# Synchronisation of the dt projection between TensorE and VectorE in the mixer's decay stage

A Trainium2 kernel in raw Bass, reviewed for correctness before it was run.

## The reference

~~~python
import math
import jax, jax.numpy as jnp
from jax import lax
import numpy as np
D_MODEL = 1024
BATCH = 1
SEQ = 512
DEPTH = 1
CHUNK = 64
N_META = 16
N_PAD = CHUNK - N_META
EPS = 1e-6
SSD_EXPAND = 2
SSD_D_INNER = SSD_EXPAND * D_MODEL
SSD_HEAD_DIM = 64
SSD_N_HEADS = SSD_D_INNER // SSD_HEAD_DIM
SSD_N_GROUPS = 8
SSD_HEADS_PER_GROUP = SSD_N_HEADS // SSD_N_GROUPS
SSD_D_STATE = 128
SSD_CONV_W = 4
SSD_CONV_DIM = SSD_D_INNER + 2 * SSD_N_GROUPS * SSD_D_STATE
SC_WIDTH = D_MODEL
SC_CONV_W = 3
N_BRANCH = 2
PEER_HEADS = 8
PEER_N_KEYS = 128
PEER_N_EXPERTS = PEER_N_KEYS * PEER_N_KEYS
PEER_D_KEY = 256
PEER_HALF = PEER_D_KEY // 2
PEER_TOPK = 16
PEER_BLOCK = CHUNK
PROJ_SIZES = (
    SSD_D_INNER,
    SSD_D_INNER,
    SSD_N_GROUPS * SSD_D_STATE,
    SSD_N_GROUPS * SSD_D_STATE,
    SSD_N_HEADS,
    SC_WIDTH,
    SC_WIDTH,
    SC_WIDTH,
    N_BRANCH * D_MODEL,
)
PROJ_TOTAL = sum(PROJ_SIZES)
def rmsnorm(x, g):
    xf = x.astype(jnp.float32)
    y = xf * lax.rsqrt(jnp.mean(xf * xf, axis=-1, keepdims=True) + EPS)
    return (y * g).astype(x.dtype)
def group_rmsnorm(y, g, groups):
    shp = y.shape
    yg = y.reshape(shp[:-1] + (groups, shp[-1] // groups)).astype(jnp.float32)
    yg = yg * lax.rsqrt(jnp.mean(yg * yg, axis=-1, keepdims=True) + EPS)
    return yg.reshape(shp) * g
def causal_dwconv(x, w):
    K = w.shape[-1]
    L = x.shape[1]
    xp = jnp.pad(x, ((0, 0), (K - 1, 0), (0, 0)))
    y = xp[:, 0:L, :] * w[:, 0]
    for k in range(1, K):
        y = y + xp[:, k:k + L, :] * w[:, k]
    return y
def ssd_chunked_scan(xdt, adt, bm, cm):
    b, L = xdt.shape[:2]
    nc = L // CHUNK
    def to_chunks(t):
        return jnp.moveaxis(t.reshape((b, nc, CHUNK) + t.shape[2:]), 1, 0)
    causal = jnp.tril(jnp.ones((CHUNK, CHUNK), dtype=bool))[None, :, :, None, None]
    def step(state, inp):
        xc, ac, bc, cc = inp
        acum = jnp.cumsum(ac.astype(jnp.float32), axis=1)
        seg = acum[:, :, None] - acum[:, None, :]
        decay = jnp.exp(jnp.where(causal, seg, -jnp.inf))
        cb = jnp.einsum('blgn,bsgn->blsg', cc, bc).astype(jnp.float32)
        y_diag = jnp.einsum('blsgr,bsgrp->blgrp', cb[..., None] * decay, xc)
        y_off = jnp.einsum('blgn,bgrpn->blgrp', cc, state) * jnp.exp(acum)[..., None]
        to_end = jnp.exp(acum[:, -1:] - acum)
        new_state = (state * jnp.exp(acum[:, -1])[..., None, None]
                     + jnp.einsum('blgn,blgr,blgrp->bgrpn', bc, to_end, xc))
        return new_state, y_diag + y_off
    state0 = jnp.zeros((b, SSD_N_GROUPS, SSD_HEADS_PER_GROUP, SSD_HEAD_DIM, SSD_D_STATE), jnp.float32)
    _, y = lax.scan(step, state0, (to_chunks(xdt), to_chunks(adt), to_chunks(bm), to_chunks(cm)))
    return jnp.moveaxis(y, 0, 1).reshape((b, L) + xdt.shape[2:])
def ssd_branch(z, xs, bs, cs, dt, valid, conv_w, conv_b, dt_bias, a_log, d_skip, norm_g, w_out):
    b, L, _ = xs.shape
    xbc = jnp.concatenate([xs, bs, cs], axis=-1)
    xbc = jax.nn.silu(causal_dwconv(xbc, conv_w) + conv_b) * valid
    xs = xbc[..., :SSD_D_INNER]
    bs = xbc[..., SSD_D_INNER:SSD_D_INNER + SSD_N_GROUPS * SSD_D_STATE]
    cs = xbc[..., SSD_D_INNER + SSD_N_GROUPS * SSD_D_STATE:]
    dt = jax.nn.softplus(dt.astype(jnp.float32) + dt_bias)
    a = -jnp.exp(a_log.astype(jnp.float32))
    xh = xs.reshape(b, L, SSD_N_GROUPS, SSD_HEADS_PER_GROUP, SSD_HEAD_DIM)
    dtg = dt.reshape(b, L, SSD_N_GROUPS, SSD_HEADS_PER_GROUP)
    y = ssd_chunked_scan(xh * dtg[..., None],
                         dtg * a.reshape(SSD_N_GROUPS, SSD_HEADS_PER_GROUP),
                         bs.reshape(b, L, SSD_N_GROUPS, SSD_D_STATE),
                         cs.reshape(b, L, SSD_N_GROUPS, SSD_D_STATE))
    y = y + xh * d_skip.reshape(SSD_N_GROUPS, SSD_HEADS_PER_GROUP)[..., None]
    y = y.reshape(b, L, SSD_D_INNER)
    y = group_rmsnorm(y * jax.nn.silu(z.astype(jnp.float32)), norm_g, SSD_N_GROUPS)
    return y.astype(xs.dtype) @ w_out
def shortconv_branch(sb, sc, sx, conv_w, w_out):
    return (sb * causal_dwconv(sc * sx, conv_w)) @ w_out
def peer_ffn(h, w_q, sub_keys, expert_u, expert_v):
    T, D = h.shape
    blocks = h.reshape(T // PEER_BLOCK, PEER_BLOCK, D)
    def one(xb):
        q = (xb @ w_q).reshape(PEER_BLOCK, PEER_HEADS, 2, PEER_HALF)
        s = jnp.einsum('thjd,hjkd->thjk', q, sub_keys).astype(jnp.float32)
        sv, si = lax.top_k(s, PEER_TOPK)
        cand = sv[:, :, 0, :, None] + sv[:, :, 1, None, :]
        cs, ci = lax.top_k(cand.reshape(PEER_BLOCK, PEER_HEADS, PEER_TOPK * PEER_TOPK), PEER_TOPK)
        i1 = jnp.take_along_axis(si[:, :, 0], ci // PEER_TOPK, axis=-1)
        i2 = jnp.take_along_axis(si[:, :, 1], ci % PEER_TOPK, axis=-1)
        eidx = i1 * PEER_N_KEYS + i2
        g = jax.nn.softmax(cs, axis=-1)
        u = expert_u[eidx]
        v = expert_v[eidx]
        act = jax.nn.gelu(jnp.einsum('td,thkd->thk', xb, u).astype(jnp.float32), approximate=False)
        return jnp.einsum('thk,thkd->td', (g * act).astype(v.dtype), v)
    return lax.map(one, blocks).reshape(T, D)
def first_inputs(seed: int = 0) -> dict:
    key = jax.random.key(seed)
    ks = jax.random.split(key, 22)
    f32 = jnp.float32
    def nrm(k, shape, scale):
        return jax.random.normal(k, shape, f32) * scale
    x = nrm(ks[0], (BATCH, SEQ, D_MODEL), 1.0)
    meta_tokens = nrm(ks[1], (N_META, D_MODEL), 1.0)
    ln_mix = 1.0 + nrm(ks[2], (DEPTH, D_MODEL), 0.02)
    w_in = nrm(ks[3], (DEPTH, D_MODEL, PROJ_TOTAL), D_MODEL ** -0.5)
    ssd_conv_w = nrm(ks[4], (DEPTH, SSD_CONV_DIM, SSD_CONV_W), SSD_CONV_W ** -0.5)
    ssd_conv_b = nrm(ks[5], (DEPTH, SSD_CONV_DIM), 0.01)
    dt0 = jnp.exp(jax.random.uniform(ks[6], (DEPTH, SSD_N_HEADS), f32, math.log(1e-3), math.log(1e-1)))
    ssd_dt_bias = dt0 + jnp.log(-jnp.expm1(-dt0))
    ssd_a_log = jnp.log(jax.random.uniform(ks[7], (DEPTH, SSD_N_HEADS), f32, 1.0, 16.0))
    ssd_d = 1.0 + nrm(ks[8], (DEPTH, SSD_N_HEADS), 0.02)
    ssd_norm = 1.0 + nrm(ks[9], (DEPTH, SSD_D_INNER), 0.02)
    ssd_w_out = nrm(ks[10], (DEPTH, SSD_D_INNER, D_MODEL), SSD_D_INNER ** -0.5)
    sc_conv_w = nrm(ks[11], (DEPTH, SC_WIDTH, SC_CONV_W), SC_CONV_W ** -0.5)
    sc_w_out = nrm(ks[12], (DEPTH, SC_WIDTH, D_MODEL), SC_WIDTH ** -0.5)
    w_o = nrm(ks[13], (DEPTH, D_MODEL, D_MODEL), D_MODEL ** -0.5)
    ln_ffn = 1.0 + nrm(ks[14], (DEPTH, D_MODEL), 0.02)
    peer_w_q = nrm(ks[15], (DEPTH, D_MODEL, PEER_HEADS * PEER_D_KEY), D_MODEL ** -0.5)
    peer_sub_keys = nrm(ks[16], (DEPTH, PEER_HEADS, 2, PEER_N_KEYS, PEER_HALF), PEER_HALF ** -0.5)
    peer_u = nrm(ks[17], (DEPTH, PEER_N_EXPERTS, D_MODEL), D_MODEL ** -0.5)
    peer_v = nrm(ks[18], (DEPTH, PEER_N_EXPERTS, D_MODEL), PEER_HEADS ** -0.5)
    ln_final = 1.0 + nrm(ks[19], (D_MODEL,), 0.02)
    return {"x": x, "meta_tokens": meta_tokens, "ln_mix": ln_mix, "w_in": w_in,
            "ssd_conv_w": ssd_conv_w, "ssd_conv_b": ssd_conv_b, "ssd_dt_bias": ssd_dt_bias,
            "ssd_a_log": ssd_a_log, "ssd_d": ssd_d, "ssd_norm": ssd_norm, "ssd_w_out": ssd_w_out,
            "sc_conv_w": sc_conv_w, "sc_w_out": sc_w_out, "w_o": w_o, "ln_ffn": ln_ffn,
            "peer_w_q": peer_w_q, "peer_sub_keys": peer_sub_keys, "peer_u": peer_u,
            "peer_v": peer_v, "ln_final": ln_final}
def first_block(x, meta_tokens, ln_mix, w_in, ssd_conv_w, ssd_conv_b, ssd_dt_bias, ssd_a_log, ssd_d,
              ssd_norm, ssd_w_out, sc_conv_w, sc_w_out, w_o, ln_ffn, peer_w_q, peer_sub_keys,
              peer_u, peer_v, ln_final):
    b = x.shape[0]
    pad = jnp.zeros((b, N_PAD, D_MODEL), x.dtype)
    meta = jnp.broadcast_to(meta_tokens[None].astype(x.dtype), (b, N_META, D_MODEL))
    h = jnp.concatenate([pad, meta, x], axis=1)
    lp = h.shape[1]
    valid = (jnp.arange(lp) >= N_PAD)[None, :, None].astype(x.dtype)
    split_idx = [int(c) for c in np.cumsum(PROJ_SIZES)[:-1]]
    for l in range(DEPTH):
        u = rmsnorm(h, ln_mix[l]) * valid
        proj = u @ w_in[l]
        z, xs, bs, cs, dt, sb, sc, sx, gates = jnp.split(proj, split_idx, axis=-1)
        y_ssd = ssd_branch(z, xs, bs, cs, dt, valid, ssd_conv_w[l], ssd_conv_b[l], ssd_dt_bias[l],
                           ssd_a_log[l], ssd_d[l], ssd_norm[l], ssd_w_out[l])
        y_sc = shortconv_branch(sb, sc, sx, sc_conv_w[l], sc_w_out[l])
        g = jax.nn.sigmoid(gates.astype(jnp.float32))
        merged = (g[..., :D_MODEL] * y_ssd + g[..., D_MODEL:] * y_sc).astype(x.dtype)
        h = h + merged @ w_o[l]
        u = rmsnorm(h, ln_ffn[l]) * valid
        ff = peer_ffn(u.reshape(-1, D_MODEL), peer_w_q[l], peer_sub_keys[l], peer_u[l], peer_v[l])
        h = h + ff.reshape(h.shape).astype(h.dtype)
    out = rmsnorm(h[:, N_PAD + N_META:], ln_final)
    return out
MIX_WIDTH = D_MODEL
ATTN_WIDTH = MIX_WIDTH // 2
N_HEADS = 8
HEAD_DIM = ATTN_WIDTH // N_HEADS
POOL_WIDTH = MIX_WIDTH - ATTN_WIDTH
POOL_WINDOWS = (2, 4, 8, 16)
N_POOL_GROUPS = len(POOL_WINDOWS)
POOL_GROUP = POOL_WIDTH // N_POOL_GROUPS
IN_WIDTH = 3 * ATTN_WIDTH + N_HEADS + POOL_WIDTH
D_FF = -(-(8 * D_MODEL) // (3 * 256)) * 256
Q_BLOCK = 128
def rmsnorm_2(x, g):
    xf = x.astype(jnp.float32)
    y = xf * lax.rsqrt(jnp.mean(xf * xf, axis=-1, keepdims=True) + EPS)
    return (y * g.astype(jnp.float32)).astype(x.dtype)
def forgetting_attention(q, k, v, log_f):
    S, Dh = q.shape[2], q.shape[3]
    c = jnp.cumsum(log_f, axis=-1)
    qf = q.astype(jnp.float32) * (Dh ** -0.5)
    kf = k.astype(jnp.float32)
    vf = v.astype(jnp.float32)
    outs = []
    for i in range(S // Q_BLOCK):
        q0, q1 = i * Q_BLOCK, (i + 1) * Q_BLOCK
        logits = jnp.einsum('bhqd,bhkd->bhqk', qf[:, :, q0:q1], kf[:, :, :q1])
        logits = logits + c[:, :, q0:q1, None] - c[:, :, None, :q1]
        t_pos = jnp.arange(q0, q1)[:, None]
        s_pos = jnp.arange(q1)[None, :]
        logits = jnp.where(s_pos <= t_pos, logits, -jnp.inf)
        p = jax.nn.softmax(logits, axis=-1)
        outs.append(jnp.einsum('bhqk,bhkd->bhqd', p, vf[:, :, :q1]))
    return jnp.concatenate(outs, axis=2).astype(q.dtype)
def multiscale_pool(u, w_pool, pool_scale):
    B, S, C = u.shape
    uf = u.astype(jnp.float32)
    cs = jnp.concatenate([jnp.zeros((B, 1, C), jnp.float32), jnp.cumsum(uf, axis=1)], axis=1)
    t = jnp.arange(S)
    groups = []
    for g, w in enumerate(POOL_WINDOWS):
        lo, hi = g * POOL_GROUP, (g + 1) * POOL_GROUP
        start = jnp.maximum(t + 1 - w, 0)
        csg = cs[:, :, lo:hi]
        window_sum = csg[:, 1:] - csg[:, start]
        count = (t + 1 - start).astype(jnp.float32)[None, :, None]
        groups.append(window_sum / count - uf[:, :, lo:hi])
    pooled = jnp.stack(groups, axis=2)
    mixed = jnp.einsum('bsgc,gcd->bsgd', pooled, w_pool.astype(jnp.float32)).reshape(B, S, C)
    return (mixed * pool_scale.astype(jnp.float32)).astype(u.dtype)
def second_inputs(seed: int = 0) -> dict:
    key = jax.random.key(seed)
    ks = jax.random.split(key, 13)
    f32 = jnp.float32
    nrm = lambda k, shape, scale: jax.random.normal(k, shape, f32) * scale
    return {
        "x": jax.random.normal(ks[0], (BATCH, SEQ, D_MODEL), f32),
        "norm1_g": 1.0 + nrm(ks[1], (DEPTH, D_MODEL), 0.05),
        "w_in": nrm(ks[2], (DEPTH, D_MODEL, IN_WIDTH), D_MODEL ** -0.5),
        "b_forget": 2.0 + nrm(ks[3], (DEPTH, N_HEADS), 0.5),
        "w_pool": nrm(ks[4], (DEPTH, N_POOL_GROUPS, POOL_GROUP, POOL_GROUP), POOL_GROUP ** -0.5),
        "pool_scale": 1.0 + nrm(ks[5], (DEPTH, POOL_WIDTH), 0.1),
        "w_out": nrm(ks[6], (DEPTH, MIX_WIDTH, D_MODEL), MIX_WIDTH ** -0.5),
        "norm2_g": 1.0 + nrm(ks[7], (DEPTH, D_MODEL), 0.05),
        "w_gate": nrm(ks[8], (DEPTH, D_MODEL, D_FF), D_MODEL ** -0.5),
        "w_up": nrm(ks[9], (DEPTH, D_MODEL, D_FF), D_MODEL ** -0.5),
        "w_down": nrm(ks[10], (DEPTH, D_FF, D_MODEL), D_FF ** -0.5),
        "final_g": 1.0 + nrm(ks[11], (D_MODEL,), 0.05),
    }
def second_block(x, norm1_g, w_in, b_forget, w_pool, pool_scale, w_out, norm2_g, w_gate, w_up, w_down, final_g):
    B, S, _ = x.shape
    for layer in range(DEPTH):
        h = rmsnorm_2(x, norm1_g[layer])
        proj = jnp.einsum('bsd,de->bse', h, w_in[layer])
        a0 = ATTN_WIDTH
        q = proj[..., 0:a0]
        k = proj[..., a0:2 * a0]
        v = proj[..., 2 * a0:3 * a0]
        f_logit = proj[..., 3 * a0:3 * a0 + N_HEADS]
        u = proj[..., 3 * a0 + N_HEADS:]
        to_heads = lambda t: t.reshape(B, S, N_HEADS, HEAD_DIM).transpose(0, 2, 1, 3)
        log_f = jax.nn.log_sigmoid(f_logit.astype(jnp.float32) + b_forget[layer].astype(jnp.float32))
        log_f = log_f.transpose(0, 2, 1)
        attn = forgetting_attention(to_heads(q), to_heads(k), to_heads(v), log_f)
        attn = attn.transpose(0, 2, 1, 3).reshape(B, S, ATTN_WIDTH)
        pool = multiscale_pool(u, w_pool[layer], pool_scale[layer])
        mixed = jnp.concatenate([attn, pool], axis=-1)
        x = x + jnp.einsum('bse,ed->bsd', mixed, w_out[layer])
        h2 = rmsnorm_2(x, norm2_g[layer])
        gate = jnp.einsum('bsd,df->bsf', h2, w_gate[layer])
        up = jnp.einsum('bsd,df->bsf', h2, w_up[layer])
        x = x + jnp.einsum('bsf,fd->bsd', jax.nn.silu(gate) * up, w_down[layer])
    return rmsnorm_2(x, final_g)
def setup_inputs(seed=0):
    out = dict(first_inputs(seed))
    for name, value in second_inputs(seed + 1).items():
        if name != "x":
            out[name + "_2"] = value
    return out
def reference(
    x, meta_tokens, ln_mix, w_in, ssd_conv_w, ssd_conv_b, ssd_dt_bias, ssd_a_log, ssd_d,
    ssd_norm, ssd_w_out, sc_conv_w, sc_w_out, w_o, ln_ffn, peer_w_q, peer_sub_keys, peer_u,
    peer_v, ln_final, norm1_g_2, w_in_2, b_forget_2, w_pool_2, pool_scale_2, w_out_2, norm2_g_2,
    w_gate_2, w_up_2, w_down_2, final_g_2,
):
    x = first_block(
        x, meta_tokens, ln_mix, w_in, ssd_conv_w, ssd_conv_b, ssd_dt_bias, ssd_a_log, ssd_d,
        ssd_norm, ssd_w_out, sc_conv_w, sc_w_out, w_o, ln_ffn, peer_w_q, peer_sub_keys, peer_u,
        peer_v, ln_final,
    )
    return second_block(
        x, norm1_g_2, w_in_2, b_forget_2, w_pool_2, pool_scale_2, w_out_2, norm2_g_2, w_gate_2,
        w_up_2, w_down_2, final_g_2,
    )
_drawn_inputs = setup_inputs
def setup_inputs(seed=0):
    import zlib
    import numpy as np
    out = dict(_drawn_inputs(seed))
    spreads = {}
    factors = {'ssd_conv_b': 3.663, 'ssd_d': 12.163, 'ssd_norm': 3.027, 'ln_ffn': 3.686}
    for name, (base, spread) in spreads.items():
        noise = np.random.default_rng([zlib.crc32(name.encode()), seed]).standard_normal(out[name].shape)
        drawn = base * np.exp(spread * noise) if base else spread * noise
        out[name] = __import__('jax').numpy.asarray(drawn.astype(out[name].dtype))
    for name, factor in factors.items():
        out[name] = (out[name] * factor).astype(out[name].dtype)
    return out
~~~

## The kernel before

This version failed with a data race:

~~~text
PsumBankConflict: PSUM bank conflict (core 0): DVE READ(ps2) and the earlier PE WRITE(ps2) both use PSUM bank 2, partitions 0-31, and nothing orders them: the earlier instruction is PE instruction #41 and engine DVE is only synchronized with PE instructions through #32. Two engines may not access one 2048-byte PSUM bank within the same 32-partition quadrant at the same time, reads included and whether or not their bytes overlap (here partitions 0-127 on PE and 0-15 on DVE): the bank is one single-ported RAM per partition and the hardware does not arbitrate. On trn2 the NEFF runs to completion and NRT reports TRAINIUM_NC_ERROR_TYPE_PSUM_COLLISION (NRT_EXEC_COMPLETED_WITH_ERR, code 1004), a colliding read can return corrupted data and a colliding Activation or DVE write is mostly dropped; measured for every pairing of a PE write, an Activation read or write and a DVE read or write in one block, clean across quadrants and across banks. Order the two with a semaphore wait, or put them on different banks. (neuron-cc's scheduler fences such pairs, in a pass concourse does not run; Tile serializes the accesses to each PSUM bank.)
Prior Instruction I-13455 :  PE Matmult out=[dt.float32@ps2_set+64:[[512, 128], [1, 32]]] in=[dt.float32@wdt_set:[[256, 128], [1, 32]], dt.float32@uT_0_set+144:[[2176, 128], [1, 128]]] start_tensor_calc=True stop_tensor_calc=False tile_size=(128, 128) tile_position=(0, 0) 
[cut]
~~~

Parts that the change does not touch are left out, as marked.

~~~python
from contextlib import ExitStack
import numpy as np
import concourse.bass as bass
from concourse import mybir
F32 = mybir.dt.float32
U32 = mybir.dt.uint32
ALU = mybir.AluOpType
ACT = mybir.ActivationFunctionType
AX = mybir.AxisListType
MUL, ADD, SUB = ALU.mult, ALU.add, ALU.subtract
T = 512
NT = 4
META = 16
WSLOT = 3072
G = 8
NEG = -3.0e38
NW = 3
NR = 8
VEC = {}
_o = 0
for _k, _w in (("lnmix", 8), ("convw", 128), ("convb", 32), ("dskip", 16), ("normg", 16), ("scw", 24),
               ("dtb", 32), ("alog", 32), ("n1", 8), ("n2", 8), ("bf", 8), ("pscale", 4), ("lnffn", 8)):
    VEC[_k] = (_o, _o + _w)
    _o += _w
NVEC = _o
CON = {"ident": (0, 128), "ut": (128, 256), "sl": (256, 384), "neg": (384, 512), "ones": (512, 640),
       "iota": (640, 656), "rc": (656, 720)}
NCON = 720
MIXERS = ((0, 2), (2, 4))
SECOND = (("attend", 0, 2), ("attend", 2, 3), ("feed", 0, 3), ("attend", 3, 4), ("feed", 3, 4))
EW = (1.5, 1.6, 1.3, 2.0)
VW = 1.5
SX = 1.6
PACE = {("attend", 0): 2.8, ("attend", 2): 1.6, ("attend", 3): 1.6}
# ... lines 35 to 64 left out
class Plan:
# ... lines 66 to 81 left out
    def load(self, key, src, n, emptied):
        k = len(self.loads)
        old = self.loads[k - NW][3] if k >= NW else None
        self.loads.append((key, src, n, emptied))
        self.slot[key] = (k % NW, 16 * (k // NW + 1))
        self.add("load", k, old)
def group(t0, t1):
    nt = t1 - t0
    m0 = META if t0 == 0 else 0
    chunks = ([(0, 16, None)] if m0 else []) + [(m0 + 128 * c, 128, c) for c in range(nt)]
    return nt, m0, m0 + 128 * nt, 128 * nt, chunks
def mmc(n, k=8):
    return k * max(64, n) / 600.0
# ... lines 95 to 106 left out
def plan_turn(pl, tag, cols):
    pl.add("norm", tag)
    for s in range(len(cols)):
        for half in range(2):
            pl.take(("turn", tag, s, half), "lo", ("act", "turn", tag, s, half))
        pl.add("turn", tag, s, p=mmc(128))
        yield True
def plan_mixer(pl, A, q, t0, t1):
    nt, m0, n, nr, chunks = group(t0, t1)
    nc_ = len(chunks)
    pl.add("phase", ("mixer", q))
    yield from plan_turn(pl, ("mix", q), list(range(nt)) + ([1] if m0 else []))
    pl.take(("dt", q), "lo", ("dve", "dt", q))
    pl.take(("cum", q), "lo", ("act", "decay", q))
    pl.add("decay", q, p=nc_ * mmc(64), v=1.5)
# ... lines 122 to 147 left out
    def pipeline(units):
        for k in range(len(units) + 2):
            for lag in range(3):
                if 0 <= k - lag < len(units) and units[k - lag][lag] is not None:
                    units[k - lag][lag]()
            yield True
    def scan(g):
        real = [(c, col, k) for c, (col, w_, k) in enumerate(chunks) if k is not None]
        pl.add("slopes", q, g)
        for c, (col, w_, k) in enumerate(chunks):
            pl.take(("back", q, g, c), "hi", ("act", "xdt", q, g, c))
            pl.add("back", q, g, c, p=0.36)
# ... lines 160 to 167 left out
        for c, col, k in real:
            pl.take(("cb", q, g, k), "hi", ("dve", "cbm", q, g, k))
            pl.add("cb", q, g, k, p=128 / 600.0, v=vc(128) + vc(512))
            if k == 0:
                yield True
        for c, (col, w_, k) in enumerate(chunks):
            pl.take(("outer", q, g, c), "hi", ("dve", "state", q, g, c))
            pl.add("outer", q, g, c, p=256 / 600.0)
# ... lines 176 to 240 left out
def plan_attend(pl, A, t0, t1):
# ... lines 242 to 271 left out
    units = [(t, h) for t in range(t0, t1) for h in range(8)]
    for u_ in range(len(units) + 2):
        for lag, part in enumerate(("front", "texp", "mixv")):
            if 0 <= u_ - lag < len(units):
                t, h = units[u_ - lag]
                kn = 128 * (t + 1)
# ... lines 278 to 374 left out
def build(nc, A, out):
    with ExitStack() as ctx:
        sem = lambda n: ctx.enter_context(nc.semaphore(n))
        sbx = lambda cx, n, s, d=F32: cx.enter_context(nc.sbuf_tensor(n, s, d))
# ... lines 379 to 389 left out
        C = {k: con[:, a:b] for k, (a, b) in CON.items()}
        W = {k: vec[:, a:b] for k, (a, b) in VEC.items()}
# ... lines 392 to 416 left out
        bank = [ctx.enter_context(nc.psum_tensor(f"ps{i}", [128, 512], F32)) for i in range(8)]
        xm = ring[NR - 1][0:16, :]
        M, CH, AT, FD = {}, {}, {}, {}
        for q, (t0, t1) in enumerate(MIXERS):
            nt, m0, n, nr, chunks = group(t0, t1)
            nc_ = len(chunks)
            with ExitStack() as pa:
                m = M[q] = {}
# ... lines 425 to 433 left out
                with ExitStack() as pb:
# ... lines 435 to 438 left out
                    for i in range(2):
# ... lines 440 to 442 left out
                        bb(f"tmpx{i}", [128, n])
                    for k in ("dt", "av", "ac", "ea", "te", "et"):
                        bb(k, [128, nc_, 32])
                    for i in range(3):
# ... lines 447 to 503 left out
        def turn_args(tag):
            kind, q = tag
            if kind == "mix":
                t0, t1 = MIXERS[q]
                nt, m0, n, nr, chunks = group(t0, t1)
                rows = [(h2[:, t0 + t, :], 128, m0 + 128 * t, x_in[t0 + t]) for t in range(nt)]
                if m0:
                    rows.append((xm, 16, 0, meta_in))
                return rows, M[q]["uT"], W["lnmix"], sm[:, 8:8 + len(rows)]
            if kind == "ch":
                t0, t1 = MIXERS[q]
# ... lines 515 to 579 left out
        def tensor(e):
# ... lines 581 to 592 left out
            for u in pl.units:
# ... lines 594 to 609 left out
                elif kind == "decay":
                    q = u[1]
                    m = M[q]
                    nt, m0, n, nr, chunks = group(*MIXERS[q])
                    b = ps("dt", q)
                    w.wait_ge(wdt_in, 16)
                    w.wait_ge(*act.at("turned", ("mix", q)))
                    for c, (col, w_, _) in enumerate(chunks):
                        for k in range(8):
                            x = mm(b[0:w_, 32 * c:32 * c + 32], m["uT"][:, k, col:col + w_],
                                   wdt[:, 32 * k:32 * k + 32], k == 0, k == 7)
                        x.then_inc(*pe.up("dt", q, c))
                    b = ps("cum", q)
                    w.wait_ge(*dve.at("av", q))
                    for c, (col, w_, _) in enumerate(chunks):
                        mm(b[0:w_, 32 * c:32 * c + 32], ut[0:w_, 0:w_], m["av"][0:w_, c, :], c == 0, True)
                    for c, (col, w_, _) in enumerate(chunks):
                        x = mm(b[:, 256 + 32 * c:288 + 32 * c], ones[0:w_, :], m["av"][0:w_, c, :], False, True)
                    x.then_inc(*pe.up("cum", q))
# ... lines 629 to 639 left out
                elif kind == "zprod":
                    _, q, g = u
                    m = M[q]
                    nt, m0, n, nr, chunks = group(*MIXERS[q])
                    wt = weights("wg", q, g, 1)
                    b = ps(*u)
# ... lines 646 to 650 left out
                elif kind == "sprod":
                    _, q, j, s_ = u
                    m = M[q]
                    nt, m0, n, nr, chunks = group(*MIXERS[q])
                    off = m0 if s_ == 0 else 0
                    wt = weights("wsc", q, j)
# ... lines 657 to 677 left out
                elif kind == "cb":
                    _, q, g, k = u
                    nt, m0, n, nr, chunks = group(*MIXERS[q])
                    col = m0 + 128 * k
                    xg = M[q][f"xc{g % 2}"]
# ... lines 683 to 693 left out
                elif kind == "y":
# ... lines 695 to 707 left out
                    if c or q:
                        w.wait_ge(*(dve.at("state", q, g, c - 1) if c else
                                    dve.at("state", q - 1, g, len(group(*MIXERS[q - 1])[4]) - 1)))
                    mm(b[:, 256:512], xg[:, 3, col:col + 128], st[:, g, :], False, True).then_inc(*pe.up(*u))
                    pe.mark("scanned", q, g)
# ... lines 713 to 721 left out
                elif kind == "oprod":
                    _, q, j, k = u
                    m = M[q]
                    nt, m0, n, nr, chunks = group(*MIXERS[q])
                    wt = weights("wgate" if k < 2 else "wso", q, j)
                    base = (0, 1024, 0, 2048)[k]
# ... lines 728 to 893 left out
        def scalar(e):
# ... lines 895 to 906 left out
            for u in pl.units:
# ... lines 908 to 911 left out
                elif kind == "norm":
# ... lines 913 to 917 left out
                    for s, (src, w_, col, ready) in enumerate(rows):
# ... lines 919 to 921 left out
                        e.activation(junk[0:w_, :], src, ACT.Square, accum_out=sm[0:w_, s:s + 1]
                                     ).then_inc(*act.up("squares", tag))
                    k = len(rows)
                    root(sm[:, 16:16 + k], sm[:, 24:24 + k], tag)
                elif kind == "turn":
# ... lines 927 to 938 left out
                elif kind == "decay":
                    q = u[1]
                    m = M[q]
                    chunks = group(*MIXERS[q])[4]
                    if q == 0:
                        e.activation(aneg[:], W["alog"], ACT.Exp).then_inc(*act.up("aexp"))
                    softplus(*[m[f"sp{i}"][:] for i in range(3)], "dt", q)
                    b = bank[pl.bank["cum", q][0]]
                    w.wait_ge(*dve.at("te", q))
                    for c, (col, w_, _) in enumerate(chunks):
                        e.activation(m["ea"][0:w_, c, :], m["ac"][0:w_, c, :], ACT.Exp).then_inc(*act.up())
                        e.activation(m["te"][0:w_, c, :], m["te"][0:w_, c, :], ACT.Exp).then_inc(*act.up())
# ... lines 951 to 1008 left out
                elif kind == "xdt":
# ... lines 1010 to 1017 left out
                    for h in range(4):
                        e.activation(m[f"xdt{c}"][0:w_, 64 * h:64 * h + 64], b[0:w_, 64 * h:64 * h + 64], ACT.Copy,
                                     scale=m["dt"][0:w_, c, 4 * g + h:4 * g + h + 1]
                                     ).then_inc(*act.up("xdt", q, g, c))
                elif kind == "expseg":
# ... lines 1023 to 1099 left out
                    w.wait_ge(*pe.at("qku", t0, s3, s_))
                    if s3 < 2:
                        e.activation(AT[t0]["qT"][:, j, :], b[:, 0:nr], ACT.Copy, scale=0.125
                                     ).then_inc(*act.up("qk", t0, s3, s_))
                    else:
                        e.activation(kT[:, j, 128 * t0:128 * t0 + nr], b[:, 0:nr], ACT.Copy
                                     ).then_inc(*act.up("qk", t0, s3, s_))
                elif kind == "pool":
                    _, t0, j = u
                    nr = AT[t0]["hT"].shape[2]
                    b = bank[pl.bank["pool", t0, j][0]]
                    w.wait_ge(*pe.at("pool", t0, j))
                    e.activation(AT[t0]["mx"][:, 4 + j, :], b[:, 0:nr], ACT.Copy, scale=W["pscale"][:, j:j + 1]
                                 ).then_inc(*act.up("pool", t0, j))
                elif kind == "val":
                    _, t0, hf, t = u
                    b = bank[pl.bank["val", t0, hf, t][0]]
                    w.wait_ge(*pe.at("val", t0, hf, t))
                    e.activation(vt[:, t0 + t, 256 * hf:256 * hf + 256], b[:, 0:256], ACT.Copy
                                 ).then_inc(*act.up("val", t0, hf, t))
                elif kind == "fgate":
                    softplus(*[AT[u[1]][f"sq{i}"][:] for i in range(3)], "f", u[1])
                elif kind == "cb2":
                    _, t0, h = u
                    nr = AT[t0]["hT"].shape[2]
                    b = bank[pl.bank["cb2", t0, h][0]]
                    w.wait_ge(*pe.at("cb2", t0, h))
                    e.activation(cb[:, h, 128 * t0:128 * t0 + nr], b[:, 0:nr], ACT.Copy
                                 ).then_inc(*act.up("cb2", t0, h))
                elif kind == "front":
                    _, t, h = u
                    m = AT[next(a for w_, a, b_ in SECOND if w_ == "attend" and a <= t < b_)]
                    kn, p = 128 * (t + 1), h % 2
                    lg, mxx = m[f"lg{p}"], m["mxx"]
                    w.wait_ge(*dve.at("logit", t, h))
                    e.activation(lg[:, 0:kn], lg[:, 0:kn], ACT.Exp, bias=mxx[:, 4 + p:5 + p],
                                 accum_out=m["den"][:, h:h + 1] if t % 2 == 0 else mxx[:, 8 + h:9 + h]
                                 ).then_inc(*act.up("exp", t, h))
                elif kind == "texp":
                    _, t, h = u
                    t0 = next(a for w_, a, b_ in SECOND if w_ == "attend" and a <= t < b_)
                    kn = 128 * (t + 1)
                    b = bank[pl.bank["texp", t, h][0]]
                    w.wait_ge(*pe.at("texp", t, h))
                    if 8 * (t - t0) + h > 1:
                        w.wait_ge(*pe.at("mixv", *((t, h - 2) if h > 1 else (t - 1, h + 6))))
                    e.activation(AT[t0][f"pT{h % 2}"][:, 0:kn], b[:, 0:kn], ACT.Copy).then_inc(*act.up("texp", t, h))
                elif kind == "aturn":
                    t = u[1]
                    t0 = next(a for w_, a, b_ in SECOND if w_ == "attend" and a <= t < b_)
                    b = bank[pl.bank["aturn", t][0]]
                    w.wait_ge(*pe.at("aturn", t))
                    e.activation(AT[t0]["mx"][:, 0:4, 128 * (t - t0):128 * (t - t0) + 128],
                                 b[:].rearrange("p (k e) -> p k e", k=4), ACT.Copy).then_inc(*act.up("aturn", t))
                elif kind == "fT":
                    _, t0, j = u
                    nr = FD[t0]["hT"].shape[2]
                    b = bank[pl.bank["gu", t0, j, 0][0]]
                    fence(w, "feed", t0)
                    w.wait_ge(*pe.at("gu", t0, j, 0))
                    e.activation(FD[t0]["fT"][:, j, :], b[:, 0:nr], ACT.Silu).then_inc(*act.up("silu", t0, j))
                elif kind == "out":
                    t0 = u[1]
                    ob = FD[t0]["ob"]
                    nt = FD[t0]["hT"].shape[2] // 128
                    for t in range(nt):
                        w.wait_ge(*dve.at("down", t0, 1, t))
                        w.wait_ge(*act.last())
                        e.activation(junk[:], h2[:, t0 + t, :], ACT.Square, accum_out=sm[:, t:t + 1]
                                     ).then_inc(*act.up("squares", ("out", t0)))
                    root(sm[:, 16:16 + nt], sm[:, 24:24 + nt], ("out", t0))
                    for t in range(nt):
                        w.wait_ge(*dve.at("out", t0, t0 + t))
                        e.dma_start(out[128 * (t0 + t):128 * (t0 + t) + 128, :], ob[t % 2]
                                    ).then_inc(stored[t % 2], 16)
                    for p in range(2):
                        w.wait_ge(stored[p], stores(t0 + nt, p))
                    e.activation(sm[:, 32:33], sm[:, 33:34], ACT.Copy).then_inc(*act.up("kept", t0))
                elif kind == "expert":
                    _, t, which, k = u
                    if which == "pv" and k == 0:
                        w.wait_ge(*dve.at("expert", t, "pu", 127))
                        if t:
                            w.wait_ge(*dve.at("expert", t - 1, "pv", 127))
                        e.activation(wgt[:], dots[:], ACT.Gelu).then_inc(*act.up("gelu", t))
                elif kind == "h3":
                    t = u[1]
                    w.wait_ge(*dve.at("h2e", t))
                    e.activation(acc[:], h2[:, t, :], ACT.Square, accum_out=se[:, 0:1]
                                 ).then_inc(*act.up("squares", ("h3", t)))
                    root(se[:, 2:3], se[:, 3:4], ("h3", t))
        def vector(e):
            w = Waits(e)
            phase = phases[0]
            past = [0, 0]
            def then():
                w.wait_ge(*dve.last())
            def rsqrt(o, ss, v, a, inv_n, *tag):
                w.wait_ge(*act.at("squares", *tag))
                then()
                e.tensor_scalar(v, ss, inv_n, 1e-6, MUL, ADD).then_inc(*dve.up("mean", *tag))
                w.wait_ge(*act.at("root", *tag))
                then()
                e.tensor_tensor(o, a, a, MUL).then_inc(*dve.up())
                then()
                e.tensor_tensor(o, o, v, MUL).then_inc(*dve.up())
                then()
                e.tensor_scalar(o, o, -0.5, 1.5, MUL, ADD).then_inc(*dve.up())
                then()
                e.tensor_tensor(o, o, a, MUL).then_inc(*dve.up("rsqrt", *tag))
                then()
            def softplus(o, x, e_, w_, l, *tag):
                then()
                e.tensor_scalar(l, x, -1.0, None, MUL).then_inc(*dve.up())
                then()
                e.tensor_tensor(l, l, x, ALU.min).then_inc(*dve.up("negabs", *tag))
                w.wait_ge(*act.at("sp_exp", *tag))
                e.tensor_scalar(w_, e_, 1.0, None, ADD).then_inc(*dve.up("onemore", *tag))
                w.wait_ge(*act.at("sp_ln", *tag))
                then()
                e.tensor_scalar(w_, w_, -1.0, None, ADD).then_inc(*dve.up())
                then()
                e.tensor_scalar(o, w_, 0.0, None, ALU.is_equal).then_inc(*dve.up())
                then()
                e.tensor_tensor(l, l, o, ADD).then_inc(*dve.up())
                e.tensor_tensor(w_, w_, o, ADD).then_inc(*dve.up())
                then()
                e.reciprocal(w_, w_).then_inc(*dve.up())
                then()
                e.tensor_tensor(l, l, w_, MUL).then_inc(*dve.up())
                then()
                e.tensor_tensor(l, l, e_, MUL).then_inc(*dve.up())
                e.tensor_scalar(o, x, 0.0, None, ALU.max).then_inc(*dve.up())
                then()
                e.tensor_tensor(o, o, l, ADD).then_inc(*dve.up("softplus", *tag))
                then()
            def top16(parts):
                k = [dve.n] * len(parts)
                for step in range(5):
                    r = 0 if step < 3 else 8
                    for i, (v16, i16, x) in enumerate(parts):
                        v8, i8 = v16[:, r:r + 8], i16[:, r:r + 8]
                        w.wait_ge(*dve.value(k[i]))
                        if step in (0, 3):
                            e.max(v8, x).then_inc(*dve.up())
                        elif step in (1, 4):
                            e.max_index(i8, v8, x).then_inc(*dve.up())
                        else:
                            e.match_replace(out=x, in_to_replace=v8, in_values=x, imm_value=NEG).then_inc(*dve.up())
                        k[i] = dve.n
            for u in pl.units:
                kind = u[0]
                if kind == "phase":
                    dve.mark(*u)
                    phase = u[1]
                elif kind == "norm":
                    tag = u[1]
                    rows, dst, gv, rs = turn_args(tag)
                    k = len(rows)
                    fence(w, *phase)
                    if tag == ("mix", 0):
                        e.memset(sm[:], 1.0).then_inc(*dve.up("smset"))
                    rsqrt(rs, sm[:, 0:k], sm[:, 16:16 + k], sm[:, 24:24 + k], 1.0 / 1024, tag)
                    w.wait_ge(con_in, 16)
                    for s in range(k):
                        e.tensor_scalar(diag[:, 128 * s:128 * s + 128], ident, rs[:, s:s + 1], None, MUL
                                        ).then_inc(*dve.up("diag", tag, s))
                elif kind == "decay":
                    q = u[1]
                    m = M[q]
                    nt, m0, n, nr, chunks = group(*MIXERS[q])
                    dt, av, te, ac = m["dt"], m["av"], m["te"], m["ac"]
                    if q == 0:
                        w.wait_ge(*act.at("aexp"))
                        e.tensor_scalar(aneg[:], aneg[:], -1.0, None, MUL).then_inc(*dve.up())
                    e.memset(dt[:], 0.0).then_inc(*dve.up())
                    e.memset(te[:], 0.0).then_inc(*dve.up())
                    then()
                    b = bank[pl.bank["dt", q][0]]
                    for c, (col, w_, _) in enumerate(chunks):
                        w.wait_ge(*pe.at("dt", q, c))
                        e.tensor_tensor(dt[0:w_, c, :], b[0:w_, 32 * c:32 * c + 32], W["dtb"][0:w_, :], ADD
                                        ).then_inc(*dve.up("dt", q))
                    flat = lambda x: x[:].rearrange("p c h -> p (c h)")
                    softplus(flat(av), flat(dt), *[m[f"sp{i}"][:] for i in range(3)], "dt", q)
                    e.tensor_copy(flat(dt), flat(av)).then_inc(*dve.up())
                    then()
                    e.tensor_tensor(av[:], dt[:], bmid(aneg[:], len(chunks)), MUL).then_inc(*dve.up("av", q))
                    b = bank[pl.bank["cum", q][0]]
                    w.wait_ge(*pe.at("cum", q))
                    for c, (col, w_, _) in enumerate(chunks):
                        e.tensor_copy(ac[0:w_, c, :], b[0:w_, 32 * c:32 * c + 32]).then_inc(*dve.up())
                    then()
                    for c, (col, w_, _) in enumerate(chunks):
                        e.tensor_tensor(te[0:w_, c, :], b[0:w_, 256 + 32 * c:288 + 32 * c], ac[0:w_, c, :], SUB
                                        ).then_inc(*dve.up("te", q))
                elif kind == "conv":
                    _, q, g, s_ = u
                    m = M[q]
                    n = group(*MIXERS[q])[2]
                    x, tx, xg = m[f"xp{xp_of[u]}"], m[f"tmpx{s_ % 2}"], m[f"xc{g % 2}"]
                    then()
                    if q == 0:
                        e.memset(x[:, 0:3], 0.0).then_inc(*dve.up("xpin", u))
                    else:
                        e.tensor_copy(x[:, 0:3], hist[:, 4 * g + s_, :]).then_inc(*dve.up("xpin", u))
                    w.wait_ge(*act.at("tap", q, g, s_))
                    q4 = (4 * g + s_) * 4
                    for k in range(1, 4):
                        if k == 3 and g > 1:
                            w.wait_ge(*pe.at("scanned", q, g - 2))
                        then()
                        e.scalar_tensor_tensor(out=tx[:] if k < 3 else xg[:, s_, :], in0=x[:, k:k + n],
                                               scalar=W["convw"][:, q4 + k:q4 + k + 1], in1=tx[:], op0=MUL, op1=ADD
                                               ).then_inc(*dve.up("conv", q, g, s_))
                elif kind == "times":
                    _, q, j = u
                    m = M[q]
                    nt, m0, n, nr, chunks = group(*MIXERS[q])
                    x, cv, sw = m[f"xp{xp_of[u]}"], m["tmpy"], W["scw"]
                    b = bank[pl.bank["sprod", q, j, 1][0]]
                    then()
                    if q == 0:
                        e.memset(x[:, 0:2], 0.0).then_inc(*dve.up())
                    else:
                        e.tensor_copy(x[:, 0:2], hsc[:, j, :]).then_inc(*dve.up())
                    w.wait_ge(*act.at("keepx", q, j))
                    w.wait_ge(*pe.at("sprod", q, j, 1))
                    e.tensor_tensor(x[:, 2:2 + n], b[:, 0:n], m["xs_"][:], MUL).then_inc(*dve.up("times", q, j))
                    then()
                    e.tensor_copy(hsc[:, j, :], x[:, n:n + 2]).then_inc(*dve.up())
                    e.tensor_scalar(cv[:], x[:, m0:m0 + nr], sw[:, 3 * j:3 * j + 1], None, MUL).then_inc(*dve.up())
                    for k in (1, 2):
                        then()
                        e.scalar_tensor_tensor(out=cv[:], in0=x[:, m0 + k:m0 + k + nr],
                                               scalar=sw[:, 3 * j + k:3 * j + k + 1], in1=cv[:], op0=MUL, op1=ADD
                                               ).then_inc(*dve.up("tapped", q, j))
                elif kind == "short":
                    _, q, j = u
                    m = M[q]
                    nr = group(*MIXERS[q])[3]
                    b = bank[pl.bank["sprod", q, j, 0][0]]
                    w.wait_ge(*pe.at("sprod", q, j, 0))
                    w.wait_ge(*dve.at("tapped", q, j))
                    e.tensor_tensor(m["scT"][:, j, :], b[:, 0:nr], m["tmpy"][:], MUL).then_inc(*dve.up(*u))
                elif kind == "xdt":
                    _, q, g, c = u
                    m = M[q]
                    col, w_, k = group(*MIXERS[q])[4][c]
                    w.wait_ge(*act.at("xdt", q, g, c))
                    w.wait_ge(*act.at("decay", q))
                    if g:
                        w.wait_ge(*pe.at("outer", q, g - 1, c))
                    e.tensor_tensor(m[f"xw{c}"][0:w_, :].rearrange("p (h e) -> p h e", h=4),
                                    m[f"xdt{c}"][0:w_, :].rearrange("p (h e) -> p h e", h=4),
                                    b3(m["te"][0:w_, c, 4 * g:4 * g + 4], 64), MUL).then_inc(*dve.up("xw", q, g, c))
                elif kind == "cb":
                    _, q, g, k = u
                    m = M[q]
                    b = bank[pl.bank["cb", q, g, k][0]]
                    w.wait_ge(*pe.at("cb", q, g, k))
                    then()
                    e.tensor_tensor(m[f"cbm{k}"][:], b[:, 0:128], ut, MUL).then_inc(*dve.up("cbm", q, g, k))
                    w.wait_ge(*act.at("seg", q, g, k))
                    then()
                    e.tensor_tensor(m["mt"][:, k], m["mt"][:, k], bmid(m[f"cbm{k}"][:], 4), MUL
                                    ).then_inc(*dve.up("mt", q, g, k))
                elif kind == "state":
                    _, q, g, c = u
                    m = M[q]
                    k = group(*MIXERS[q])[4][c][2]
                    b2 = bank[pl.bank["outer", q, g, c][0]]
                    w.wait_ge(*pe.at("outer", q, g, c))
                    if k is None:
                        e.tensor_copy(st[:, g, :], b2[:, 0:256]).then_inc(*dve.up("state", q, g, c))
                    else:
                        b = bank[pl.bank["y", q, g, c][0]]
                        yc = m["yh"][:, k, 256 * g:256 * g + 256]
                        w.wait_ge(*act.at("stscale", *u))
                        e.tensor_tensor(st[:, g, :], st[:, g, :], b2[:, 0:256], ADD).then_inc(*dve.up("state", q, g, c))
                        w.wait_ge(*act.at("yoff", *u))
                        e.tensor_tensor(yc, yc, b[:, 0:256], ADD).then_inc(*dve.up("yin", q, g, c))
                        w.wait_ge(*act.at("z", q, g))
                        then()
                        e.tensor_tensor(yc, yc, m[f"zs{g % 2}"][:, k, :], MUL).then_inc(*dve.up("yz", q, g, k))
                elif kind == "ynorm":
                    q = u[1]
                    m = M[q]
                    nt = group(*MIXERS[q])[0]
                    w.wait_ge(*act.at("yss", q))
                    rsqrt(m["rs0"][:], m["ss"][:].rearrange("p c g -> p (c g)"), m["rs1"][:], m["rs2"][:], 1.0 / 256,
                          "y", q)
                    for c in range(nt):
                        yv = m["yh"][:, c, :].rearrange("p (g e) -> p g e", g=8)
                        e.tensor_tensor(yv, yv, b3(m["rs0"][:, 8 * c:8 * c + 8], 256), MUL).then_inc(*dve.up("ynorm", q))
                elif kind == "merged":
                    _, q, j = u
                    m = M[q]
                    nr = group(*MIXERS[q])[3]
                    g1 = m["g1"]
                    fence(w, "turned", q)
                    for k in (2, 3):
                        b = bank[pl.bank["oprod", q, j, k][0]]
                        w.wait_ge(*act.at("gates", q, j, 1))
                        w.wait_ge(*pe.at("oprod", q, j, k))
                        e.tensor_tensor(g1[:, k - 2, :], g1[:, k - 2, :], b[:, 0:nr], MUL).then_inc(*dve.up("mg", q, j, k))
                    then()
                    e.tensor_tensor(m["mg"][:, j, :], g1[:, 0, :], g1[:, 1, :], ADD).then_inc(*dve.up("merged", q, j))
                elif kind == "wo":
                    _, q, hf, t = u
                    t0 = MIXERS[q][0]
                    b = bank[pl.bank["wo", q, hf, t][0]]
                    hv = h2[:, t0 + t, 256 * hf:256 * hf + 256]
                    w.wait_ge(*pe.at("wo", q, hf, t))
                    e.tensor_tensor(hv, hv, b[:, 0:256], ADD).then_inc(*dve.up("wo", q, hf, t))
                elif kind == "top":
                    _, q, h = u
                    m = CH[q]
                    nt = group(*MIXERS[q])[0]
                    w.wait_ge(*act.at("score", q, 2 * h + 1))
                    top16([(m["sv"][:, t, 2 * h + j, :], m["si"][:, t, 2 * h + j, :],
                            m["s_sb"][:, 2 * h + j, 128 * t:128 * t + 128]) for t in range(nt) for j in range(2)])
                elif kind == "pairs":
                    _, q, h = u
                    m = CH[q]
                    nt = group(*MIXERS[q])[0]
                    then()
                    for t in range(nt):
                        e.tensor_copy(m["sif"][:, t, 2 * h:2 * h + 2, :], m["si"][:, t, 2 * h:2 * h + 2, :]
                                      ).then_inc(*dve.up())
                    for t in range(nt):
                        e.tensor_tensor(m["cand"][:, t, :].rearrange("p (a b) -> p a b", a=16),
                                        b3(m["sv"][:, t, 2 * h, :], 16), bmid(m["sv"][:, t, 2 * h + 1, :], 16), ADD
                                        ).then_inc(*dve.up())
                    top16([(m["cv"][:, t, h, :], m["ci"][:, t, h, :], m["cand"][:, t, :]) for t in range(nt)])
                elif kind == "slots":
                    _, q, t = u
                    m = CH[q]
                    i = t - MIXERS[q][0]
                    oh, cx = m["oh1"], m["cx1"]
                    then()
                    e.tensor_scalar(m["cu1"][:], m["ci"][:, i], 15, None, ALU.bitwise_and).then_inc(*dve.up())
                    then()
                    e.tensor_copy(cx[:], m["cu1"][:]).then_inc(*dve.up())
                    then()
                    for half in range(2):
                        hh = 4 * half
                        e.tensor_tensor(oh[:, hh:hh + 4, :].rearrange("p h (a b) -> p (h a) b", b=16),
                                        b3(cx[:, hh:hh + 4, :].rearrange("p h k -> p (h k)"), 16), bmid(C["iota"], 64),
                                        ALU.is_equal).then_inc(*dve.up("slots", q, t, half))
                elif kind == "first":
                    _, q, t = u
                    m = CH[q]
                    i = t - MIXERS[q][0]
                    gt = gate[:, t, :].rearrange("p (h k) -> p h k", h=8)
                    i4 = m["sif"][:, i].rearrange("p (h j) k -> p h j k", j=2)
                    oh, cx, rd = m["oh0"], m["cx0"], m["rd"]
                    e.tensor_scalar(m["cu0"][:], m["ci"][:, i], 4, None, ALU.logical_shift_right).then_inc(*dve.up())
                    e.tensor_reduce(rd[:], m["cv"][:, i], AX.X, ALU.max).then_inc(*dve.up())
                    then()
                    e.tensor_copy(cx[:], m["cu0"][:]).then_inc(*dve.up())
# ... lines 1461 to 1650 left out
        for u in pl.units:
            if u[0] in ("conv", "times"):
                xp_of[u] = len([x for x in xp_of if x[1] == u[1]]) % 3
        def stores(t, p):
            return 16 * len([i for w_, a, b_ in SECOND if w_ == "feed" for i in range(a, min(b_, t)) if (i - a) % 2 == p])
        programs = (("sync", sync), ("gpsimd", gpsimd), ("vector", vector), ("scalar", scalar), ("tensor", tensor))
        for name, program in programs:
# ... lines 1658 to 1734 left out
def kernel(**inputs):
# ... lines 1736 to 1739 left out
    A = {k: nc.dram_tensor("in_" + k, a.shape, F32, kind="ExternalInput").ap() for k, a in arrays.items()}
    out = nc.dram_tensor("out_0", (T, 1024), F32, kind="ExternalOutput").ap()
# ... lines 1742 to 1745 left out
~~~

## The change

The decay stage multiplies the turned, normalised rows by `wdt`, one group of eight accumulating matmuls per chunk, with all chunks side by side in one PSUM bank. VectorE adds the dt bias while it moves each chunk to SBUF, and softplus, the cumulative sums and the exponentials follow. The change makes VectorE wait for the last chunk's matmuls before it reads any chunk, so that TensorE has finished with the bank when the reads begin.

~~~diff
--- before.py
+++ after.py
@@ -1276,9 +1276,9 @@
                     e.memset(te[:], 0.0).then_inc(*dve.up())
                     then()
                     b = bank[pl.bank["dt", q][0]]
                     for c, (col, w_, _) in enumerate(chunks):
-                        w.wait_ge(*pe.at("dt", q, c))
+                        w.wait_ge(*pe.at("dt", q, len(chunks) - 1))
                         e.tensor_tensor(dt[0:w_, c, :], b[0:w_, 32 * c:32 * c + 32], W["dtb"][0:w_, :], ADD
                                         ).then_inc(*dve.up("dt", q))
                     flat = lambda x: x[:].rearrange("p c h -> p (c h)")
                     softplus(flat(av), flat(dt), *[m[f"sp{i}"][:] for i in range(3)], "dt", q)
~~~

## The check

The check is the build for the chip, then a run in the instruction-level simulator with its race detector on. The run must end, and the outputs must be finite and agree with the reference within bounds. The ways it can end:

A. it passes
B. a data race: two accesses to the same memory (SBUF, PSUM or DRAM) that nothing orders, a PSUM bank conflict among them
C. a semaphore race: a wait that different increments can meet, or an increment or clear that is not ordered with a wait and can change what the wait sees
D. deadlock or hang: instructions wait on each other for ever, whether the build finds the cycle, the simulator stops, or the run times out
E. NaN or inf turns up in an output or on the way
F. wrong values: finite, but they differ from the reference by more than the check allows
G. a read of memory that was never written or still holds another tile's data, or an access out of bounds
H. the build refuses the kernel: no space, an operand or instruction that the hardware rules do not allow, or a check of the builder such as low-precision accumulation
I. the chip stops the program with an error

## The review, before the run

**The reported conflict.** For q = 0, `group(0, 2)` gives three chunks of widths 16, 128 and 128. They use columns 0-31, 32-63 and 64-95 of one bank. Chunk 0 ended at PE #32, so chunk 1 is #33-40 and chunk 2 starts at #41, the instruction the report names. VectorE had waited only for #32 and read partitions 0-15 while PE still wrote quadrant 0. The columns are disjoint, but the PSUM page of the Trainium skill says two engines must be kept apart by bank and quadrant, not by address.

The new wait is `pe.at("dt", q, len(chunks) - 1)`. Its key is raised by `x.then_inc(*pe.up("dt", q, c))` on the last matmul of the last chunk. Matmuls finish in program order, so this covers all 24 matmuls for q = 0 and all 16 for q = 1. Both engines take `chunks` from the same `group(*MIXERS[q])`, so the key exists.

**Deadlock.** Within the dt loop PE waits on nothing from VectorE. Its waits are `wdt_in`, `act.at("turned", ...)` and the bank's release, all before the first matmul. PE next needs VectorE at `dve.at("av", q)`, after the last dt increment. The later wait closes no cycle. The waits for chunks 1 and 2 repeat a value already met, which is harmless.

**Release of the dt bank.** It is emptied by `("dve", "dt", q)`, raised once per chunk. The last raise follows the last read, provided the key keeps its final value, as other multi-increment keys here require (`"te"`, `"conv"`).

**The cum bank.** PE raises `"cum"` once, after the last matmul. VectorE waits for it, then reads. ScalarE waits for `dve.at("te", q)` before its part and is the engine that frees the bank. The three engines take turns.

**dt accumulation bits.** Each chunk starts with `k == 0`. That clears the bank's bits but not its data, and the earlier chunk's group is already complete. Safe.

**cum accumulation bits, the least trusted visible place.** For q = 0 the only start is chunk 0, with 16 output partitions, so only quadrant 0 is cleared. Chunk 1 then writes `b[0:128, 32:64]` without a start, and the `ones` products write columns 256-351 on all partitions. Quadrants 1-3 depend on the bits left by the bank's earlier user.
- If "lo" is four rotating banks, six turn halves precede dt. That puts dt on bank 2, which matches the report, and cum on bank 3.
- Bank 3 was last used by a turn half. If each of its four transposes starts its own group, only columns 384-511 keep set bits, so columns 32-95 and 256-351 overwrite correctly.
- If the turn starts only once per bank, stale values would be added. That code is not shown, and this change does not alter it.

**SBUF side.**
- `dt` and `te` are zeroed, then `then()`, so softplus over whole partitions reads written data even for the 16-row chunk.
- `ac` is read only on `0:w_`.
- softplus begins with `then()`, which covers the bias adds.
- `av` is complete before `dve.up("av", q)`, which PE awaits.

**Other shared banks.** In `state`, VectorE waits for `act.at("yoff", *u)` before reading the y bank's first half, so the two readers are ordered. `times`, `short`, `merged` and `wo` each wait for the product they read. `pool`, `val`, `cb2`, `texp` and `aturn` each wait for a PE mark before ScalarE reads. The attention forget-gate evacuation is not shown; the same per-part signalling there would give the same conflict.

**Numerics.** Arithmetic and operand order are unchanged; only the wait moved.

The edit closes the reported race and adds no hazard. What remains is code beyond the point where the earlier run stopped.

A 0.64, B 0.17, C 0.02, D 0.03, E 0.02, F 0.08, G 0.02, H 0.01, I 0.01

Forecast: A.

## The result

The version passed the check. It also gave the right result on a Trainium2 chip.

## Why

**The dt bank.** The earlier run decides this place. It named PE #41 as a write to `ps2` that nothing ordered against VectorE's read of partitions 0-15, because VectorE was synchronised only through #32.

The message fits a count. For q = 0, `group(0, 2)` gives chunks of 16, 128 and 128 rows at columns 0, 16 and 144 of `uT`. Each takes eight matmuls. If #32 ends chunk 0, chunk 1 is #33-40 and #41 opens chunk 2. The printed operands agree: `uT_0_set+144`, `ps2_set+64` and `start_tensor_calc=True`.

Chunk 0's read and chunk 2's write touch different columns. They share a bank and quadrant 0, and that is what must be kept apart.

The changed line `w.wait_ge(*pe.at("dt", q, len(chunks) - 1))` waits for the increment on the last matmul of the last chunk. PE finishes matmuls in order, so all 24 writes for q = 0 and all 16 for q = 1 precede the first VectorE read. PE waits for nothing from VectorE inside that loop, so the later wait closes no cycle.

**The next writer of that bank.** In the same `decay` unit, PE runs `w.wait_ge(*dve.at("av", q))` before its cum matmuls. VectorE raises `av` only after the bias adds and softplus. PE therefore issues every later write, to whatever bank, after the dt reads are done. This holds even apart from the release key `("dve", "dt", q)`.

**The cum bank.** PE raises `"cum"` once, on its last matmul, and VectorE waits for it before its first read. ScalarE passes `w.wait_ge(*dve.at("te", q))` before its part, so the three engines take turns.

**Accumulation bits in the cum bank.** Only chunk 0 starts a group, through `c == 0`. For q = 1 that chunk has 128 output partitions, so the start clears all four quadrants and later writes to other columns overwrite. For q = 0 it has 16, so only quadrant 0 is cleared. Quadrants 1-3 then depend on bits left by the bank's earlier user. The right values in the simulator and on the chip show that no stale sum large enough to fail the comparison entered in those runs.

**Small slips that would break it (not run, except the first).**
- Waiting for `("dt", q, c)` inside the loop is the earlier version, and it failed.
- A fixed index 2 would suit q = 0. For q = 1 there are two chunks, so it would name an increment that PE never makes.
- Moving the PE wait on `av` ahead of the dt matmuls would make a cycle, since `av` needs dt.

**What the evidence does not settle.** Which earlier instruction, if any, leaves the bits clear in the columns that the cum products use in quadrants 1-3 for q = 0 is not visible. Another order of bank use might break it. One passing run also does not show which of the other waits are needed.

## On a chip

By the page "PSUM — Partial Sum Buffer" of the Trainium skill, bits and data persist from earlier kernels in the same NRT process, and nothing reports a wrong sum. The right result on the chip answers this for that run; that the q = 0 cum group is safe after any earlier kernel is not shown.

## The review in hindsight

The forecast was right. The deciding step was "Matmuls finish in program order, so this covers all 24 matmuls for q = 0 and all 16 for q = 1", joined to the check that PE's next printed wait on VectorE is at `av`, after the last dt increment. Together they close both the race and the possible cycle.

One doubt was left open needlessly. The release of the dt bank was called safe "provided the key keeps its final value". The printed PE code settles it without the key: `w.wait_ge(*dve.at("av", q))` stands before the cum matmuls, and `av` follows every dt read.

The cum bits were named as the least trusted place, which is fair. The doubt belongs to q = 0 alone, because for q = 1 the start spans 128 partitions. The review wrote "For q = 0" but did not say that q = 1 is safe.

## What to carry to other kernels

When several accumulation groups share one PSUM bank and quadrant and PE does not wait for the reader between them, a reader on another engine must wait for the last group that PE writes there, not just for the group it is about to read; disjoint columns do not separate the engines. After moving such a wait later, check that the producer needs nothing before that last increment that the reader does only after the moved wait. Check too that the index exists on every trip, as `len(chunks) - 1` does for both three and two chunks.
